# A change to a kernel

A Trainium2 kernel in Tile. Each change is traced through the code before it is run; then its result is given, and at the end why.

## The inputs

From the reference program:

~~~python
D_MODEL = 1024
BATCH = 1
SEQ = 4096
DEPTH = 1
D_HYENA = 768
D_LRU = 768
D_MIX = D_HYENA + D_LRU
N_HYENA_GROUPS = 12
N_LRU_HEADS = 12
LRU_HEAD_DIM = D_LRU // N_LRU_HEADS
D_IN = 4 * D_HYENA + 2 * D_LRU
HYENA_SHORT_CONV = 3
LRU_CONV = 4
FILTER_EMB_DIM = 33
FILTER_BANDS = (FILTER_EMB_DIM - 1) // 2
FILTER_HIDDEN = 64
FILTER_TARGET = 1e-2
FAST_DECAY_PCT = 0.3
SLOW_DECAY_PCT = 1.5
MIN_DECAY = math.log(FILTER_TARGET) / FAST_DECAY_PCT
MAX_DECAY = math.log(FILTER_TARGET) / SLOW_DECAY_PCT
LRU_C = 8.0
EPS = 1e-6
kernel_name = "hymba_hyena_rglru_bidir_block"
_drawn_inputs = setup_inputs
def setup_inputs(seed: int = 0) -> dict:
    key = jax.random.key(seed)
    ks = iter(jax.random.split(key, 40))
    f32 = jnp.float32
    def nrm(shape, scale):
        return jax.random.normal(next(ks), shape, f32) * scale
    x = jax.random.normal(next(ks), (BATCH, SEQ, D_MODEL), f32)
    a_c = jax.random.uniform(next(ks), (DEPTH, 2, D_LRU), f32, 0.9, 0.999)
    a_base = a_c ** (1.0 / LRU_C)
    lru_lam = jnp.log(a_base) - jnp.log1p(-a_base)
    return {
        "x": x,
        "norm_g": 1.0 + nrm((DEPTH, D_MODEL), 0.02),
        "w_in": nrm((DEPTH, D_MODEL, D_IN), D_MODEL ** -0.5),
        "hy_conv_w": nrm((DEPTH, HYENA_SHORT_CONV, 3 * D_HYENA), HYENA_SHORT_CONV ** -0.5),
        "hy_conv_b": nrm((DEPTH, 3 * D_HYENA), 0.02),
        "flt_w1": nrm((DEPTH, FILTER_EMB_DIM, FILTER_HIDDEN), FILTER_EMB_DIM ** -0.5),
        "flt_b1": nrm((DEPTH, FILTER_HIDDEN), 0.02),
        "flt_f1": 1.0 + nrm((DEPTH, FILTER_HIDDEN), 0.02),
        "flt_w2": nrm((DEPTH, FILTER_HIDDEN, FILTER_HIDDEN), FILTER_HIDDEN ** -0.5),
        "flt_b2": nrm((DEPTH, FILTER_HIDDEN), 0.02),
        "flt_f2": 1.0 + nrm((DEPTH, FILTER_HIDDEN), 0.02),
        "flt_w3": nrm((DEPTH, FILTER_HIDDEN, FILTER_HIDDEN), FILTER_HIDDEN ** -0.5),
        "flt_b3": nrm((DEPTH, FILTER_HIDDEN), 0.02),
        "flt_f3": 1.0 + nrm((DEPTH, FILTER_HIDDEN), 0.02),
        "flt_w4": nrm((DEPTH, FILTER_HIDDEN, 2 * D_HYENA), FILTER_HIDDEN ** -0.5),
        "hy_skip": nrm((DEPTH, D_HYENA), 0.5),
        "lru_conv_w": nrm((DEPTH, LRU_CONV, D_LRU), LRU_CONV ** -0.5),
        "lru_conv_b": nrm((DEPTH, D_LRU), 0.02),
        "lru_wa": nrm((DEPTH, 2, N_LRU_HEADS, LRU_HEAD_DIM, LRU_HEAD_DIM), LRU_HEAD_DIM ** -0.5),
        "lru_ba": nrm((DEPTH, 2, D_LRU), 0.02),
        "lru_wx": nrm((DEPTH, 2, N_LRU_HEADS, LRU_HEAD_DIM, LRU_HEAD_DIM), LRU_HEAD_DIM ** -0.5),
        "lru_bx": nrm((DEPTH, 2, D_LRU), 0.02),
        "lru_lam": lru_lam,
        "hy_out_g": 1.0 + nrm((DEPTH, D_HYENA), 0.02),
        "lru_out_g": 1.0 + nrm((DEPTH, D_LRU), 0.02),
        "w_out": nrm((DEPTH, D_MIX, D_MODEL), D_MIX ** -0.5),
        "final_g": 1.0 + nrm((D_MODEL,), 0.02),
    }
def setup_inputs(seed=0):
    import zlib
    import numpy as np
    out = dict(_drawn_inputs(seed))
    spreads = {}
    factors = {'norm_g': 3.19,
     'hy_conv_b': 4.44,
     'flt_b1': 8.0,
     'flt_f1': 8.0,
     'flt_b2': 8.0,
     'flt_f2': 8.0,
     'flt_b3': 8.0,
     'flt_f3': 64.0,
     'lru_ba': 25.488,
     'lru_bx': 23.331,
     'hy_out_g': 35.928,
     'lru_out_g': 33.237,
     'final_g': 7.85}
    for name, (base, spread) in spreads.items():
        noise = np.random.default_rng([zlib.crc32(name.encode()), seed]).standard_normal(out[name].shape)
        drawn = base * np.exp(spread * noise) if base else spread * noise
        out[name] = __import__('jax').numpy.asarray(drawn.astype(out[name].dtype))
    for name, factor in factors.items():
        out[name] = (out[name] * factor).astype(out[name].dtype)
    return out
~~~

## The kernel

This version passes the check below.

~~~python
import itertools
import math
from contextlib import ExitStack
import numpy as np
import concourse.bass as bass
import concourse.tile as tile
from concourse import mybir
from concourse.masks import make_identity
from concourse._compat import with_exitstack
F32 = mybir.dt.float32
F32R = mybir.dt.float32r
AF = mybir.ActivationFunctionType
ALU = mybir.AluOpType
PSUM = bass.MemoryType.PSUM
DRAM = bass.MemoryType.DRAM
P = 128
L = 4096
D = 1024
C = 768
CB = C // P
KT = D // P
TC = 512
NCH = L // TC
NX = 12
S3 = 0.85
AHEAD = 3
EPS = 1e-6
TWO_PI = 2.0 * math.pi
CW1 = 6.28125
CW2 = float(np.float32(np.floor((TWO_PI - CW1) * 2.0 ** 22) / 2.0 ** 22))
CW3 = float(np.float32(TWO_PI - CW1 - CW2))
MAGIC = 1.5 * 2.0 ** 23
PI_LO = 3.1415925
def shape_constants():
    f = np.float32
    t = np.linspace(0.0, 1.0, L, dtype=f)
    w = f(2.0 * math.pi / L) * np.arange(L, dtype=f)
    bands = np.linspace(1e-4, 15, 16, dtype=f)
    ang = (w[:, None] * bands[None, :]).astype(f).astype(np.float64)
    z = np.concatenate([t[:, None], np.cos(ang), -np.sin(ang)], 1).astype(f)
    zf = np.zeros((P, L), f)
    zf[:33] = z.T
    zf[64:97, 1:] = z[:0:-1].T
    tn = np.zeros((P, 64), f)
    tn[:64] = -t.reshape(64, 64)
    trev = np.ones(L, f)
    trev[1:] = t[:0:-1]
    tn[64:] = -trev.reshape(64, 64)
    lo, hi = math.log(1e-2) / 0.3, math.log(1e-2) / 1.5
    absd = np.abs(np.linspace(lo, hi, C, dtype=f))[None, :]
    pp = np.arange(128)[:, None].astype(np.float64)
    k1 = np.arange(64)[None, :].astype(np.float64)
    fa = np.zeros((128, 128))
    fa[:, :64] = np.cos(TWO_PI * pp * k1 / 128)
    fa[:, 64:] = -np.sin(TWO_PI * pp * k1 / 128)
    fa[:, 64] = np.cos(math.pi * pp[:, 0])
    j = np.arange(64)
    tb = np.zeros((128, 65, 128))
    ib = np.zeros((128, 65, 128))
    for k in range(65):
        th = TWO_PI * ((j[:, None] * (k + 128 * j[None, :])) % 8192) / 8192
        c, s = np.cos(th), np.sin(th)
        if k == 0 or k == 64:
            r = 0 if k == 0 else 64
            tb[r:r + 64, k, :64] = c
            tb[r:r + 64, k, 64:] = -s
        else:
            tb[:64, k, :64] = c
            tb[:64, k, 64:] = -s
            tb[64:, k, :64] = s
            tb[64:, k, 64:] = c
        wre = np.concatenate([c.T, s.T], 1)
        wim = np.concatenate([-s.T, c.T], 1)
        if k == 0:
            wre[:, 64:] = 0
            wim[:, 64:] = 0
        if k == 64:
            wre = np.concatenate([np.zeros((64, 64)), c.T], 1)
            wim = np.concatenate([np.zeros((64, 64)), -s.T], 1)
        ib[:64, k], ib[64:, k] = wre, wim
    p64 = np.arange(64)[None, :].astype(np.float64)
    kk = np.arange(64)[:, None].astype(np.float64)
    fi = np.zeros((128, 64))
    fi[:64] = 2 * np.cos(TWO_PI * kk * p64 / 128) / 8192
    fi[0] = 1.0 / 8192
    fi[64:] = -2 * np.sin(TWO_PI * kk * p64 / 128) / 8192
    fi[64] = np.cos(math.pi * p64[0]) / 8192
    return dict(c_zf=zf, c_tn=tn, c_absd=absd.astype(f), c_fa=fa.astype(f), c_tb=tb.astype(f),
                c_ib=ib.astype(f), c_fi=fi.astype(f))
@with_exitstack
def tile_hymba_block(ctx: ExitStack, tc: tile.TileContext, a: dict, out: bass.AP, dbg=None):
    nc = tc.nc
    dram = ctx.enter_context(tc.tile_pool(name="dram", bufs=1, space=DRAM))
    cst = ctx.enter_context(tc.tile_pool(name="cst", bufs=1))
    xs = [[dram.tile([P, 2, TC], F32, name=f"xs{n}_{kt}") for kt in range(KT)] for n in range(NCH)]
    xb_d = [dram.tile([P, L], F32, name=f"xbd{b}") for b in range(CB)]
    ut_d = dram.tile([L, C], F32, name="utd")
    x0_d = [dram.tile([P, L], F32, name=f"x0d{b}") for b in range(CB)]
    y_d = [[dram.tile([P, L], F32, name=f"yd{r}_{b}") for b in range(CB)] for r in range(2)]
    yf_d = [dram.tile([P, L], F32, name=f"yfd{b}") for b in range(CB)]
    s_d = [dram.tile([2, CB, P, TC], F32, name=f"sd{n}") for n in range(NCH)]
    ef_d = dram.tile([2, 64, 64, C], F32, name="efd")
    eu_d = dram.tile([2, 64, 64, C], F32, name="eud")
    ey_d = dram.tile([2, 64, 64, C], F32, name="eyd")
    ident = cst.tile([P, P], F32, name="ident")
    make_identity(nc, ident)
    ones = cst.tile([P, 1], F32, name="ones")
    nc.vector.memset(ones, 1.0)
    epsb = cst.tile([P, 1], F32, name="epsb")
    nc.vector.memset(epsb, EPS)
    rn = cst.tile([P, CB], F32, name="rn")
    main = ctx.enter_context(tc.tile_pool(name="main", bufs=1))
    psctx = ExitStack()
    pcfg = dict(pool=psctx.enter_context(tc.tile_pool(name="psa", bufs=1, space=PSUM)), mm=3, aux=2)
    right = ExitStack()
    xpool = right.enter_context(tc.tile_pool(name="xpool", bufs=1, side="right"))
    NW = 10
    def mm_ps():
        return pcfg["pool"].tile([P, TC], F32, name="mm", bufs=pcfg["mm"])
    def aux_ps():
        return pcfg["pool"].tile([P, 2, 512], F32, name="aux", bufs=pcfg["aux"])
    blocks = lambda ap: ap.rearrange("(b c) -> b c", c=P)
    rows2 = lambda ap: ap.rearrange("d (b c) -> (d b) c", c=P)
    groups = [
        [("ng", blocks(a["norm_g"][0]), 8), ("lcw", rows2(a["lru_conv_w"][0]), 24), ("lcb", blocks(a["lru_conv_b"][0]), 6),
         ("hcw", rows2(a["hy_conv_w"][0]), 54), ("hcb", blocks(a["hy_conv_b"][0]), 18)],
        [("ba", rows2(a["lru_ba"][0]), 12), ("bx", rows2(a["lru_bx"][0]), 12), ("lam", rows2(a["lru_lam"][0]), 12),
         ("hog", blocks(a["hy_out_g"][0]), 6), ("log", blocks(a["lru_out_g"][0]), 6)]
        + [(n, a["flt_" + n], 1) for n in ("b1", "f1", "b2", "f2", "b3", "f3")],
    ]
    par = {}
    def load_params(gi, eng):
        rows = cst.tile([P, P], F32, name="rows", bufs=2)
        nc.vector.memset(rows, 0.0)
        cols = cst.tile([P, P], F32, name=f"cols{gi}")
        r0 = 0
        for name, src, n in groups[gi]:
            w = src.shape[-1]
            for q in range(0, P, w):
                eng.dma_start(rows[r0:r0 + n, q:q + w], src)
            par[name] = (cols, r0)
            r0 += n
        ps = aux_ps()[:, 0, 0:P]
        nc.tensor.transpose(ps, rows, ident)
        nc.vector.tensor_copy(cols, ps)
    def prm(name, i):
        t, c0 = par[name]
        return t[:, c0 + i:c0 + i + 1]
    half_b = cst.tile([P, 24], F32, name="half_b")
    sp4 = cst.tile([P, 12], F32, name="sp4")
    nsp4 = cst.tile([P, 12], F32, name="nsp4")
    fb = cst.tile([P, 3], F32, name="fb")
    def derived_params():
        nc.vector.tensor_scalar(half_b, par["ba"][0][:, 0:24], 0.5, None, op0=ALU.mult)
        for li in range(3):
            nc.vector.tensor_tensor(fb[:, li:li + 1], prm(f"b{li + 1}", 0), prm(f"f{li + 1}", 0), ALU.mult)
        t = lambda n: cst.tile([P, 12], F32, name="sp_" + n)
        lam = par["lam"][0][:, par["lam"][1]:par["lam"][1] + 12]
        e = t("e")
        nc.scalar.activation(e, lam, AF.Abs)
        nc.scalar.activation(e, e, AF.Exp, scale=-1.0)
        s = t("s")
        nc.vector.tensor_scalar(s, e, 2.0, None, op0=ALU.add)
        nc.vector.reciprocal(s, s)
        nc.vector.tensor_tensor(s, e, s, ALU.mult)
        s2 = t("s2")
        nc.vector.tensor_tensor(s2, s, s, ALU.mult)
        acc = t("acc")
        nc.vector.memset(acc, 1.0 / 17)
        for k in range(15, 0, -2):
            nc.vector.tensor_tensor(acc, acc, s2, ALU.mult)
            nc.vector.tensor_scalar(acc, acc, 1.0 / k, None, op0=ALU.add)
        nc.vector.tensor_tensor(acc, acc, s, ALU.mult)
        nc.vector.tensor_scalar(e, lam, -1.0, 0.0, op0=ALU.mult, op1=ALU.max)
        nc.vector.scalar_tensor_tensor(acc, acc, 2.0, e, op0=ALU.mult, op1=ALU.add)
        nc.vector.tensor_scalar(sp4, acc, 4.0, None, op0=ALU.mult)
        nc.vector.tensor_scalar(nsp4, acc, -4.0, None, op0=ALU.mult)
    halo = cst.tile([P, 24, 3], F32, name="halo")
    nc.gpsimd.memset(halo, 0.0)
    def phase_x():
        tiles = []
        with tc.tile_pool(name="xp", bufs=1, side="right") as xp:
            for n in range(NCH):
                xt = [xp.tile([P, D], F32, name="xt", bufs=4) for _ in range(4)]
                ss = xp.tile([P, 4], F32, name="ss", bufs=2)
                for q in range(4):
                    t0 = n * TC + q * P
                    nc.sync.dma_start(xt[q], a["x"][0, t0:t0 + P, :])
                    sq = xp.tile([P, D], mybir.dt.bfloat16, name="sq", bufs=1)
                    nc.scalar.activation(sq, xt[q], AF.Square, accum_out=ss[:, q:q + 1])
                rt = xp.tile([P, 4], F32, name="rt", bufs=2)
                nc.scalar.activation(rt, ss, AF.Sqrt, bias=epsb, scale=1.0 / D)
                nc.vector.reciprocal(rt, rt)
                for q in range(4):
                    nc.vector.tensor_scalar(xt[q], xt[q], rt[:, q:q + 1], None, op0=ALU.mult)
                chunk = []
                for kt in range(0, KT, 2):
                    ps = aux_ps()
                    for h in range(2):
                        for q in range(4):
                            nc.tensor.transpose(ps[:, h, q * P:(q + 1) * P], xt[q][:, (kt + h) * P:(kt + h + 1) * P], ident)
                    for h in range(2):
                        g = prm("ng", kt + h)
                        x = xpool.tile([P, 2, TC], F32R, name="x", bufs=NX)
                        nc.scalar.activation(x[:, 0], ps[:, h], AF.Copy, scale=g)
                        nc.vector.scalar_tensor_tensor(x[:, 1], ps[:, h], g, x[:, 0].bitcast(F32),
                                                       op0=ALU.mult, op1=ALU.subtract)
                        nc.sync.dma_start(xs[n][kt + h], x.bitcast(F32))
                        chunk.append(x)
                yield n, chunk
    def load_x(n):
        chunk = []
        for kt in range(KT):
            x = xpool.tile([P, 2, TC], F32R, name="x", bufs=NX)
            nc.sync.dma_start(x.bitcast(F32), xs[n][kt])
            chunk.append(x)
        return chunk
    def load_w(e):
        stg = xpool.tile([P, KT, P], F32, name="s4", bufs=2)
        nc.sync.dma_start(stg, a["w_in"][0][:, e * P:(e + 1) * P].rearrange("(k p) e -> p k e", p=P))
        w = main.tile([P, 2, KT, P], F32R, name="w", bufs=NW)
        nc.vector.tensor_copy(w[:, 0], stg)
        nc.vector.tensor_tensor(w[:, 1], stg, w[:, 0].bitcast(F32), ALU.subtract)
        return w
    def inproj(es, chunks=None):
        get = lambda n: load_x(n) if chunks is None else next(chunks)[1]
        nxt = get(0)
        wt = {e: load_w(e) for e in es}
        for n in range(NCH):
            x = nxt
            for i, e in enumerate(es):
                if i == AHEAD and n + 1 < NCH:
                    nxt = get(n + 1)
                w = wt[e]
                ps = mm_ps()
                for kt in range(KT):
                    nc.tensor.matmul(ps, lhsT=w[:, 0, kt, :], rhs=x[kt][:, 0], start=kt == 0, stop=False)
                    nc.tensor.matmul(ps, lhsT=w[:, 0, kt, :], rhs=x[kt][:, 1], start=False, stop=False)
                    nc.tensor.matmul(ps, lhsT=w[:, 1, kt, :], rhs=x[kt][:, 0], start=False, stop=kt == KT - 1)
                consume(n, e, ps)
                yield
        if chunks is not None:
            for _ in chunks:
                pass
    def conv(n, hi, ps, w, b):
        K = len(w)
        last = n == NCH - 1
        R = xpool.tile([P, TC + 8], F32, name="raw", bufs=2)
        nc.gpsimd.tensor_copy(R[:, 0:K - 1], halo[:, hi, 0:K - 1])
        nc.scalar.activation(R[:, K - 1:K - 1 + TC], ps, AF.Copy)
        if last:
            nc.gpsimd.memset(R[:, K - 1 + TC:TC + 2 * K - 3], 0.0)
        else:
            nc.gpsimd.tensor_copy(halo[:, hi, 0:K - 1], R[:, TC:TC + K - 1])
        skip = K - 2 if n == 0 else 0
        N = TC + (K - 2 if last else 0)
        y = xpool.tile([P, TC + 8], F32, name="cv", bufs=3)
        nc.scalar.activation(y[:, :N], R[:, 0:N], AF.Identity, scale=w[0], bias=b)
        for k in range(1, K):
            nc.vector.scalar_tensor_tensor(y[:, :N], R[:, k:k + N], w[k], y[:, :N], op0=ALU.mult, op1=ALU.add)
        return y, skip, N, n * TC - (K - 2)
    def store_conv(res, dst):
        y, skip, N, t0 = res
        nc.sync.dma_start(dst[:, t0 + skip:t0 + N], y[:, skip:N])
    hold = {}
    def store_u(b, res):
        y, skip, N, t0 = res
        dst = ut_d[:, b * P:(b + 1) * P]
        ps = pcfg["pool"].tile([P, 4, P], F32, name="tp", bufs=1)
        for q in range(4):
            nc.tensor.transpose(ps[:, q, :], y[:, q * P:(q + 1) * P], ident)
        th = xpool.tile([P, 4, P], F32, name="ut", bufs=2)
        nc.scalar.activation(th, ps, AF.Copy)
        if skip:
            nc.sync.dma_start(dst[0:P - 1], th[1:, 0, :])
            nc.sync.dma_start(dst[P - 1:4 * P - 1].rearrange("(q t) c -> t q c", t=P), th[:, 1:, :])
        else:
            nc.sync.dma_start(dst[t0:t0 + TC].rearrange("(q t) c -> t q c", t=P), th)
        if N > TC:
            ps = pcfg["pool"].tile([P, 4, P], F32, name="tp", bufs=1)
            nc.tensor.transpose(ps[0:1, 0, :], y[:, TC:TC + 1], ident)
            th = xpool.tile([P, 4, P], F32, name="ut", bufs=2)
            nc.scalar.activation(th[0:1, 0], ps[0:1, 0], AF.Copy)
            nc.sync.dma_start(dst[L - 1:L], th[0:1, 0])
    def consume(n, e, ps):
        if 24 <= e < 30:
            i = e - 24
            store_conv(conv(n, 18 + i, ps, [prm("lcw", 6 * k + i) for k in range(4)], prm("lcb", i)), xb_d[i])
        elif e < 18:
            r = conv(n, e, ps, [prm("hcw", 18 * k + e) for k in range(3)], prm("hcb", e))
            if e < 6:
                hold[e] = r
            elif e < 12:
                store_conv(r, x0_d[e - 6])
            else:
                y, N = r[0], r[2]
                nc.vector.tensor_tensor(y[:, :N], y[:, :N], hold.pop(e - 12)[0][:, :N], ALU.mult)
                store_u(e - 12, r)
        else:
            g = xpool.tile([P, TC + 8], F32, name="cv", bufs=3)
            nc.scalar.activation(g[:, :TC], ps, AF.Silu)
            r, i = (0, e - 18) if e < 24 else (1, e - 30)
            nc.sync.dma_start(s_d[n][r, i], g[:, :TC])
    def phase_lru():
        T = 1024
        NT = L // T
        with tc.tile_pool(name="lru", bufs=1) as lp:
            for b in range(CB):
                wg = lp.tile([P, 4, P], F32, name="wg")
                nc.gpsimd.memset(wg, 0.0)
                for d in range(2):
                    for gi, nm in enumerate(("lru_wa", "lru_wx")):
                        for hh in range(2):
                            nc.sync.dma_start(wg[64 * hh:64 * hh + 64, 2 * d + gi, 64 * hh:64 * hh + 64],
                                              a[nm][0, d, 2 * b + hh])
                for d in range(2):
                    c = d * CB + b
                    col = lambda t: t[:, c:c + 1]
                    order = list(range(NT)) if d == 0 else list(range(NT - 1, -1, -1))
                    prev = None
                    for pair in (order[0:2], order[2:4]):
                        part = []
                        for n in pair:
                            sl = slice(n * T, (n + 1) * T)
                            xb = lp.tile([P, T], F32, name="xb", bufs=2)
                            nc.sync.dma_start(xb, xb_d[b][:, sl])
                            aa = lp.tile([P, T], F32, name="aa", bufs=3)
                            bb = lp.tile([P, T], F32, name="bb", bufs=3)
                            th = lp.tile([P, T], F32, name="th", bufs=2)
                            m2 = lp.tile([P, T], F32, name="m2", bufs=2)
                            for gi, t in enumerate((th, bb)):
                                ps = aux_ps()
                                for h in range(2):
                                    nc.tensor.matmul(ps[:, h], lhsT=wg[:, 2 * d + gi, :], rhs=xb[:, h * 512:(h + 1) * 512],
                                                     start=True, stop=True)
                                nc.scalar.activation(t, ps.rearrange("p h t -> p (h t)"), AF.Tanh, scale=0.5,
                                                     bias=half_b[:, 12 * gi + c:12 * gi + c + 1])
                            nc.scalar.activation(aa, th, AF.Exp, scale=col(nsp4), bias=col(nsp4))
                            nc.scalar.activation(th, th, AF.Tanh, scale=col(sp4), bias=col(sp4))
                            nc.vector.tensor_tensor(m2, aa, aa, ALU.mult)
                            nc.vector.scalar_tensor_tensor(m2, m2, 1.0, th, op0=ALU.add, op1=ALU.mult)
                            nc.vector.scalar_tensor_tensor(bb, bb, 1.0, xb, op0=ALU.add, op1=ALU.mult)
                            part.append((n, sl, aa, bb, m2))
                            yield
                        for _, _, _, _, m2 in part:
                            nc.scalar.activation(m2, m2, AF.Sqrt, scale=0.25)
                        for n, sl, aa, bb, m2 in part:
                            if n == order[0]:
                                f = 0 if d == 0 else T - 1
                                nc.vector.memset(m2[:, f:f + 1], 0.5)
                            nc.vector.tensor_tensor(bb, bb, m2, ALU.mult)
                            if d == 0:
                                ini = 0.0 if prev is None else prev[:, T - 1:T]
                                nc.vector.tensor_tensor_scan(bb, aa, bb, ini, op0=ALU.mult, op1=ALU.add)
                                nc.sync.dma_start(yf_d[b][:, sl], bb)
                            else:
                                hf = lp.tile([P, T], F32, name="hf", bufs=1)
                                nc.sync.dma_start(hf, yf_d[b][:, sl])
                                ini = 0.0 if prev is None else prev[:, 0:1]
                                nc.vector.tensor_tensor_scan(bb[:, ::-1], aa[:, ::-1], bb[:, ::-1], ini,
                                                             op0=ALU.mult, op1=ALU.add)
                                nc.vector.tensor_tensor(hf, hf, bb, ALU.add)
                                nc.sync.dma_start(y_d[1][b][:, sl], hf)
                            prev = bb
                        yield
    NH = 384
    def hv(t):
        return t[:, :, 0:NH]
    def cv2(t):
        return t.rearrange("p (h c) -> p h c", h=2)
    def phase_filter():
        with ExitStack() as st:
            hid = []
            for i in range(2):
                t = main.tile([P, 2, KT, P], F32R, name="w", bufs=NW).bitcast(F32).rearrange("p a b c -> p (a b c)")
                nc.sync.dma_start(t, a["c_zf"][:, i * 2048:(i + 1) * 2048])
                hid.append(t)
            yield
            with tc.tile_pool(name="flm", bufs=1) as fm:
                T = 1024
                for li, (nm, kk_) in enumerate((("w1", 33), ("w2", 64), ("w3", 64))):
                    wb = fm.tile([P, P], F32, name="b" + nm)
                    nc.vector.memset(wb, 0.0)
                    nc.sync.dma_start(wb[0:kk_, 0:64], a["flt_" + nm][0])
                    nc.sync.dma_start(wb[64:64 + kk_, 64:], a["flt_" + nm][0])
                    for n in range(L // T):
                        hc = hid[n // 2][:, n % 2 * T:(n % 2 + 1) * T]
                        ps = aux_ps()
                        for q in range(2):
                            nc.tensor.matmul(ps[:, q], lhsT=wb, rhs=hc[:, q * 512:(q + 1) * 512], start=True, stop=True)
                        ar = fm.tile([P, T], F32, name="ar", bufs=2)
                        nc.scalar.activation(ar, ps.rearrange("p h t -> p (h t)"), AF.Identity, scale=prm(f"f{li + 1}", 0),
                                             bias=fb[:, li:li + 1])
                        kk = fm.tile([P, T], F32, name="kk", bufs=2)
                        nc.vector.tensor_scalar(kk, ar, 1.0 / TWO_PI, MAGIC, op0=ALU.mult, op1=ALU.add)
                        nc.vector.tensor_scalar(kk, kk, MAGIC, None, op0=ALU.subtract)
                        for cw in (CW1, CW2, CW3):
                            nc.vector.scalar_tensor_tensor(ar, kk, -cw, ar, op0=ALU.mult, op1=ALU.add)
                        nc.vector.tensor_scalar(ar, ar, PI_LO, -PI_LO, op0=ALU.min, op1=ALU.max)
                        nc.scalar.activation(hc, ar, AF.Sin)
                        yield
                nc.vector.memset(hid[0][64:, 0:1], 0.0)
            fw = st.enter_context(tc.tile_pool(name="flt", bufs=1))
            w4 = fw.tile([P, C], F32, name="w4")
            nc.sync.dma_start(w4[0:64, :], a["flt_w4"][0, :, 0:C])
            nc.sync.dma_start(w4[64:, :], a["flt_w4"][0, :, C:2 * C])
            absd = fw.tile([P, C], F32, name="absd")
            nc.sync.dma_start(absd, a["c_absd"].partition_broadcast(P)[:, 0, :])
            tn = fw.tile([P, 64], F32, name="tn")
            nc.sync.dma_start(tn, a["c_tn"])
            fa = fw.tile([P, P], F32, name="fa")
            nc.sync.dma_start(fa, a["c_fa"])
            lhs = []
            for i in range(3):
                t = fw.tile([P, 2, 64], F32, name=f"lh{i}")
                nc.gpsimd.memset(t, 0.0)
                lhs.append(t)
            hv3 = [t.rearrange("k (p j) -> k p j", j=64) for t in hid]
            ev = ef_d.rearrange("r k j c -> (r k) j c")
            JB = 1
            kw = fw.tile([P, JB + 1, C], F32, name="kw", bufs=2)
            nc.vector.memset(kw[:, JB, :], 0.0)
            for grp in list(range(1, 64 // JB)) + [0]:
                for jj in range(JB):
                    j = grp * JB + jj
                    lh = lhs[j % 3]
                    for i in range(2):
                        for q in range(2):
                            nc.gpsimd.tensor_copy(lh[64 * i:64 * i + 64, i, 32 * q:32 * q + 32],
                                                  hv3[q][64 * i:64 * i + 64, :, j])
                    win = fw.tile([P, C], F32, name="win", bufs=2)
                    nc.scalar.activation(win, absd, AF.Exp, scale=tn[:, j:j + 1])
                    ps = aux_ps()
                    for h in range(2):
                        nc.tensor.matmul(ps[:, h, :NH], lhsT=lh.rearrange("k h p -> k (h p)"), rhs=w4[:, h * NH:(h + 1) * NH],
                                         start=True, stop=True)
                    nc.vector.tensor_tensor(cv2(kw[:, jj]), hv(ps), cv2(win), ALU.mult)
                kn = fw.tile([P, JB + 1, C], F32, name="kw", bufs=2)
                acc = kn[:, JB, :]
                nc.vector.tensor_reduce(acc, kw.rearrange("p j c -> p c j"), axis=mybir.AxisListType.X, op=ALU.add,
                                        apply_absolute_value=True)
                if grp == 0:
                    pn = aux_ps()[:, 0, 0:CB]
                    for b in range(CB):
                        nc.tensor.matmul(pn[:, b:b + 1], lhsT=acc[:, b * P:(b + 1) * P], rhs=ones, start=True, stop=True)
                    nc.vector.tensor_scalar(rn, pn, EPS, None, op0=ALU.add)
                    nc.vector.reciprocal(rn, rn)
                    skr = fw.tile([P, C], F32, name="win", bufs=2)[0:1]
                    nc.sync.dma_start(skr, a["hy_skip"])
                    pr = aux_ps()
                    for h in range(2):
                        nc.tensor.matmul(pr[0:1, h, :NH], lhsT=ones, rhs=acc[:, h * NH:(h + 1) * NH], start=True, stop=True)
                    nc.vector.scalar_tensor_tensor(cv2(skr), hv(pr)[0:1], EPS, cv2(skr), op0=ALU.add, op1=ALU.mult)
                    nc.vector.tensor_tensor(kw[0:1, 0, :], kw[0:1, 0, :], skr, ALU.add)
                stg = fw.tile([P, JB, C], F32, name="stg", bufs=2)
                for jj in range(JB):
                    ps = aux_ps()
                    for h in range(2):
                        nc.tensor.matmul(ps[:, h, :NH], lhsT=fa, rhs=kw[:, jj, h * NH:(h + 1) * NH], start=True, stop=True)
                    nc.scalar.activation(cv2(stg[:, jj]), hv(ps), AF.Copy)
                nc.sync.dma_start(ev[:, grp * JB:(grp + 1) * JB, :], stg)
                kw = kn
                yield 0.8
    def phase_u():
        JB = 2
        with tc.tile_pool(name="uu", bufs=1) as up:
            f0 = up.tile([P, P], F32, name="f0")
            nc.sync.dma_start(f0[0:64], a["c_fa"][0:64])
            nc.sync.dma_start(f0[64:], a["c_fa"][0:64])
            fu = up.tile([P, 2, P], F32R, name="fu")
            nc.vector.tensor_copy(fu[:, 0], f0)
            nc.vector.tensor_tensor(fu[:, 1], f0, fu[:, 0].bitcast(F32), ALU.subtract)
            ev = eu_d.rearrange("r k j c -> (r k) j c")
            uv = ut_d.rearrange("(p j) c -> p j c", j=64)
            for g in range(64 // JB):
                ui = up.tile([64, JB, C], F32, name="uin", bufs=3)
                nc.sync.dma_start(ui, uv[:, g * JB:(g + 1) * JB, :])
                t = up.tile([P, JB, C], F32R, name="ut", bufs=2)
                nc.vector.tensor_copy(t[0:64], ui)
                nc.vector.tensor_tensor(t[64:], ui, t[0:64].bitcast(F32), ALU.subtract)
                stg = up.tile([P, JB, C], F32, name="ustg", bufs=3)
                for j in range(JB):
                    ps = aux_ps()
                    for h in range(2):
                        for w in range(2):
                            nc.tensor.matmul(ps[:, h, :NH], lhsT=fu[:, w], rhs=t[:, j, h * NH:(h + 1) * NH],
                                             start=w == 0, stop=w == 1)
                    nc.scalar.activation(cv2(stg[:, j]), hv(ps), AF.Copy)
                nc.sync.dma_start(ev[:, g * JB:(g + 1) * JB, :], stg)
                yield 3.0
    sgn = cst.tile([P, 1], F32, name="sgn")
    nc.vector.memset(sgn[0:64], -1.0)
    nc.vector.memset(sgn[64:], 1.0)
    def phase_mid():
        with tc.tile_pool(name="mid", bufs=1) as mp:
            def load(src, s, name):
                t = mp.tile([P, C], F32, name=name, bufs=3)
                nc.sync.dma_start(t, src[:, s].rearrange("r j c -> r j c"))
                return t
            def tabs(k):
                r = []
                for nm in ("c_tb", "c_ib"):
                    t = mp.tile([P, P], F32, name=nm, bufs=3)
                    nc.sync.dma_start(t, a[nm][:, k, :])
                    r.append(t)
                return r
            def dft(w, t):
                ps = aux_ps()
                for h in range(2):
                    nc.tensor.matmul(ps[:, h, :NH], lhsT=w, rhs=t[:, h * NH:(h + 1) * NH], start=True, stop=True)
                return hv(ps)
            def spectrum(ef, eu, tb):
                ph = dft(tb, ef)
                ha = mp.tile([P, C], F32, name="ha", bufs=2)
                hb = mp.tile([P, C], F32, name="hb", bufs=2)
                nc.scalar.activation(cv2(ha)[0:64], ph[0:64], AF.Copy)
                nc.vector.tensor_copy(cv2(ha)[64:], ph[0:64])
                nc.scalar.activation(cv2(hb)[64:], ph[64:], AF.Copy)
                nc.scalar.activation(cv2(hb)[0:64], ph[64:], AF.Copy)
                pu = dft(tb, eu)
                us = mp.tile([P, C], F32, name="us", bufs=2)
                nc.scalar.activation(cv2(us)[0:64], pu[64:], AF.Copy)
                nc.vector.tensor_copy(cv2(us)[64:], pu[0:64])
                r = mp.tile([P, C], F32, name="r", bufs=2)
                nc.vector.tensor_tensor(cv2(r), pu, cv2(ha), ALU.mult)
                nc.gpsimd.tensor_tensor(us, us, hb, ALU.mult)
                nc.vector.scalar_tensor_tensor(r, us, sgn, r, op0=ALU.mult, op1=ALU.add)
                return r
            def inverse(terms, s):
                ps = aux_ps()
                for h in range(2):
                    for m, (w, t) in enumerate(terms):
                        nc.tensor.matmul(ps[:, h, :NH], lhsT=w, rhs=t[:, h * NH:(h + 1) * NH], start=m == 0,
                                         stop=m == len(terms) - 1)
                o = mp.tile([P, C], F32, name="o", bufs=2)
                nc.scalar.activation(cv2(o), hv(ps), AF.Copy)
                nc.sync.dma_start(ey_d[:, s].rearrange("r j c -> r j c"), o)
            pend = None
            for k in range(64):
                ef, eu = load(ef_d, k, "ef"), load(eu_d, k, "eu")
                terms = []
                for kk in ((0, 64) if k == 0 else (k,)):
                    tb, ib = tabs(kk)
                    terms.append((ib, spectrum(ef, eu, tb)))
                    yield 1.5
                if pend is not None:
                    inverse(*pend)
                yield 1.5
                pend = (terms, k)
            inverse(*pend)
    def phase_iy():
        JB = 16
        with tc.tile_pool(name="iy", bufs=1) as ip:
            fi = ip.tile([P, 64], F32, name="fi")
            nc.sync.dma_start(fi, a["c_fi"])
            ev = ey_d.rearrange("r k j c -> (r k) j c")
            for b in range(CB):
                y = ip.tile([P, L], F32, name="yh", bufs=2)
                nc.sync.dma_start(y, x0_d[b])
                for g in range(64 // JB):
                    ps = aux_ps().rearrange("p h (j q) -> p (h j) q", q=64)
                    for j in range(JB):
                        if j % 8 == 0:
                            e = ip.tile([P, 8, P], F32, name="e", bufs=5)
                            j0 = g * JB + j
                            nc.sync.dma_start(e, ev[:, j0:j0 + 8, b * P:(b + 1) * P])
                        nc.tensor.matmul(ps[:, j, :], lhsT=e[:, j % 8, :], rhs=fi, start=True, stop=True)
                    v = y.rearrange("c (p j) -> c p j", j=64)[:, :, g * JB:(g + 1) * JB]
                    nc.vector.scalar_tensor_tensor(v, ps.rearrange("c j p -> c p j"), rn[:, b:b + 1], v,
                                                   op0=ALU.mult, op1=ALU.mult)
                    yield 5.5
                nc.sync.dma_start(y_d[0][b], y)
    def phase_out():
        T = 256
        with tc.tile_pool(name="oa", bufs=1) as oa, tc.tile_pool(name="ob", bufs=1, side="right") as ob:
            gfin = ob.tile([P, D], F32, name="gfin")
            nc.sync.dma_start(gfin, a["final_g"].partition_broadcast(P))
            wos = []
            for i in range(2 * CB):
                stg = ob.tile([P, D], F32, name="ostg", bufs=2)
                nc.sync.dma_start(stg, a["w_out"][0, i * P:(i + 1) * P, :])
                g = prm("hog", i) if i < CB else prm("log", i - CB)
                w = (main.tile([P, 2, KT, P], F32R, name="w", bufs=NW) if i < NW
                     else ob.tile([P, 2, KT, P], F32R, name=f"w{i}")).rearrange("p h k e -> p h (k e)")
                nc.scalar.activation(w[:, 0], stg, AF.Copy, scale=g)
                nc.vector.scalar_tensor_tensor(w[:, 1], stg, g, w[:, 0].bitcast(F32), op0=ALU.mult, op1=ALU.subtract)
                wos.append(w)
            for m in range(L // T):
                os_ = []
                for q in range(2):
                    o = ob.tile([P, D], F32, name="o", bufs=4)
                    nc.sync.dma_start(o, a["x"][0, m * T + q * P:m * T + (q + 1) * P, :])
                    os_.append(o)
                for r in range(2):
                    S = oa.tile([P, CB, T], F32, name="S", bufs=2)
                    y = oa.tile([P, CB, T], F32, name="y", bufs=2)
                    t0 = m * T % TC
                    nc.sync.dma_start(S, s_d[m * T // TC][r].rearrange("i p t -> p i t")[:, :, t0:t0 + T])
                    for b in range(CB):
                        nc.sync.dma_start(y[:, b, :], y_d[r][b][:, m * T:(m + 1) * T])
                    nc.vector.tensor_tensor(S, S, y, ALU.mult)
                    nc.scalar.activation(y, y, AF.Square)
                    A = oa.tile([P, 2, CB, T], F32R, name="A", bufs=2)
                    nc.scalar.activation(A[:, 0], S, AF.Copy)
                    nc.vector.tensor_tensor(A[:, 1], S, A[:, 0].bitcast(F32), ALU.subtract)
                    sy = oa.tile([P, T], F32, name="sy", bufs=2)
                    nc.vector.tensor_reduce(sy, y.rearrange("p b t -> p t b"), axis=mybir.AxisListType.X, op=ALU.add)
                    pss = mm_ps()[:, 0:2]
                    for q in range(2):
                        nc.tensor.matmul(pss[:, q:q + 1], lhsT=sy[:, q * P:(q + 1) * P], rhs=ones, start=True, stop=True)
                    rr = ob.tile([P, 2], F32, name="rr", bufs=4)
                    nc.scalar.activation(rr, pss, AF.Sqrt, scale=1.0 / C, bias=epsb)
                    nc.vector.reciprocal(rr, rr)
                    for q in range(2):
                        ps = aux_ps()
                        for h in range(2):
                            sl = slice(h * 512, (h + 1) * 512)
                            for b in range(CB):
                                w = wos[r * CB + b]
                                ht, lt = A[:, 0, b, q * P:(q + 1) * P], A[:, 1, b, q * P:(q + 1) * P]
                                nc.tensor.matmul(ps[:, h], lhsT=ht, rhs=w[:, 0, sl], start=b == 0, stop=False)
                                nc.tensor.matmul(ps[:, h], lhsT=ht, rhs=w[:, 1, sl], start=False, stop=False)
                                nc.tensor.matmul(ps[:, h], lhsT=lt, rhs=w[:, 0, sl], start=False, stop=b == CB - 1)
                        o = os_[q]
                        nc.vector.scalar_tensor_tensor(o, ps.rearrange("p h c -> p (h c)"), rr[:, q:q + 1], o,
                                                       op0=ALU.mult, op1=ALU.add)
                for q in range(2):
                    o = os_[q]
                    sq = ob.tile([P, D], F32, name="osq", bufs=2)
                    fs = ob.tile([P, 1], F32, name="fs", bufs=4)
                    nc.scalar.activation(sq, o, AF.Square, accum_out=fs)
                    nc.scalar.activation(fs, fs, AF.Sqrt, scale=1.0 / D, bias=epsb)
                    nc.vector.reciprocal(fs, fs)
                    nc.vector.scalar_tensor_tensor(sq, o, fs, gfin, op0=ALU.mult, op1=ALU.mult)
                    nc.sync.dma_start(out[0, m * T + q * P:m * T + (q + 1) * P, :], sq)
    uvp = lambda i: [i, 12 + i]
    def weave(*streams):
        st = [[g, n, 0.0] for g, n in streams]
        while st:
            x = min(st, key=lambda v: v[2] / v[1])
            try:
                w = next(x[0])
                x[2] += 1.0 if w is None else w
            except StopIteration:
                st.remove(x)
    flt = phase_filter()
    p1 = inproj([24, 25, 26, 27, 28, 29] + uvp(0), phase_x())
    load_params(0, nc.gpsimd)
    for _ in range(4):
        next(p1)
    load_params(1, nc.sync)
    derived_params()
    next(flt)
    weave((itertools.islice(p1, 20), 20), (itertools.islice(flt, 12), 12))
    weave((p1, 40), (flt, 32 * 1.6))
    weave((inproj(uvp(1) + uvp(2) + uvp(3) + uvp(4) + uvp(5)), 80), (phase_lru(), 72))
    psctx.close()
    pcfg.update(pool=psctx.enter_context(tc.tile_pool(name="psb", bufs=1, space=PSUM)), mm=2, aux=3)
    weave((itertools.chain(inproj(list(range(6, 12)) + [18, 19, 20]), inproj([21, 22, 23] + list(range(30, 36)))), 144),
          (itertools.chain(phase_u(), phase_mid(), phase_iy()), (32 * 3.0 + 64 * 3.0 + 24 * 5.5) * S3))
    right.close()
    phase_out()
    psctx.close()
    if dbg:
        for name, dst in dbg.items():
            src = dict(x0=x0_d, xb=xb_d, yh=y_d[0], yl=y_d[1])[name]
            for b in range(CB):
                nc.sync.dma_start(dst[b * P:(b + 1) * P], src[b])
_INS = ['x', 'norm_g', 'w_in', 'hy_conv_w', 'hy_conv_b', 'flt_w1', 'flt_b1', 'flt_f1', 'flt_w2', 'flt_b2', 'flt_f2',
        'flt_w3', 'flt_b3', 'flt_f3', 'flt_w4', 'hy_skip', 'lru_conv_w', 'lru_conv_b', 'lru_wa', 'lru_ba', 'lru_wx',
        'lru_bx', 'lru_lam', 'hy_out_g', 'lru_out_g', 'w_out', 'final_g']
def kernel(**inputs):
    import concourse.bacc as _bacc
    from concourse.bass_utils import run_bass_kernel_spmd as _run
    nc = _bacc.Bacc("TRN2", target_bir_lowering=False, num_devices=1)
    arrays, args = {}, {}
    given = {name: np.ascontiguousarray(inputs[name]) for name in _INS}
    given.update(shape_constants())
    for name, v in given.items():
        arrays[f"in_{name}_dram"] = v
        args[name] = nc.dram_tensor(f"in_{name}_dram", v.shape, mybir.dt.from_np(v.dtype), kind="ExternalInput").ap()
    out = nc.dram_tensor("out_0_dram", (1, L, D), F32, kind="ExternalOutput").ap()
    with tile.TileContext(nc, schedule_with_timeline_sim=True) as tc:
        tile_hymba_block(tc, args, out)
    r = _run(nc, [arrays], core_ids=[0])
    return r.results[0]["out_0_dram"]
~~~

## The check

Each version is built for the chip and then run in the instruction-level simulator with its race detector on. The run must end, and the outputs must be finite and agree with the reference within bounds. A version can fail by a data race, a semaphore race, a deadlock, NaN or inf, wrong values, a read of memory that it has not written, or a refusal by the build. The simulator fills memory that was never written with NaN and refuses most reads of bytes that still belong to an earlier tile. Tile gives a tile its slot at its first write; tiles of one tag take their slots in the order in which the code first writes them, while other ready work may be reordered; a deadlock over slots is found when the kernel is built.

## Change 1, to the kernel above

~~~diff
--- before.py
+++ after.py
@@ -194,19 +194,16 @@
                 for q in range(4):
                     nc.vector.tensor_scalar(xt[q], xt[q], rt[:, q:q + 1], None, op0=ALU.mult)
                 chunk = []
-                for kt in range(0, KT, 2):
-                    ps = aux_ps()
-                    for h in range(2):
-                        for q in range(4):
-                            nc.tensor.transpose(ps[:, h, q * P:(q + 1) * P], xt[q][:, (kt + h) * P:(kt + h + 1) * P], ident)
-                    for h in range(2):
-                        g = prm("ng", kt + h)
-                        x = xpool.tile([P, 2, TC], F32R, name="x", bufs=NX)
-                        nc.scalar.activation(x[:, 0], ps[:, h], AF.Copy, scale=g)
-                        nc.vector.scalar_tensor_tensor(x[:, 1], ps[:, h], g, x[:, 0].bitcast(F32),
-                                                       op0=ALU.mult, op1=ALU.subtract)
-                        nc.sync.dma_start(xs[n][kt + h], x.bitcast(F32))
-                        chunk.append(x)
+                for kt in range(KT):
+                    ps = mm_ps()
+                    for q in range(4):
+                        nc.tensor.transpose(ps[:, q * P:(q + 1) * P], xt[q][:, kt * P:(kt + 1) * P], ident)
+                    g = prm("ng", kt)
+                    x = xpool.tile([P, 2, TC], F32R, name="x", bufs=NX)
+                    nc.scalar.activation(x[:, 0], ps, AF.Copy, scale=g)
+                    nc.vector.scalar_tensor_tensor(x[:, 1], ps, g, x[:, 0].bitcast(F32), op0=ALU.mult, op1=ALU.subtract)
+                    nc.sync.dma_start(xs[n][kt], x.bitcast(F32))
+                    chunk.append(x)
                 yield n, chunk
     def load_x(n):
         chunk = []
~~~

### Trace

**Step 1. The diff, in order.** There is one hunk, in `phase_x`.
- `for kt in range(0, KT, 2)` becomes `for kt in range(KT)`, and the inner `h` loops go.
- `ps = aux_ps()` (tag "aux", `[P, 2, 512]`, two banks, `bufs=2`) becomes `ps = mm_ps()` (tag "mm", `[P, TC]`, one bank, `bufs=pcfg["mm"]`, which is 3 in pool "psa").
- The transposes write `ps[:, q * P:(q + 1) * P]` from `xt[q][:, kt * P:(kt + 1) * P]`.
- The gain is `prm("ng", kt)`. The ScalarE and VectorE reads take `ps` whole. Tag "x" keeps `bufs=NX`, 12. The store goes to `xs[n][kt]`.

**Step 2. Indices and values.** Old index `kt + h` with kt in 0,2,4,6 and h in 0,1 gives 0..7. New `kt` gives 0..7.
- At kt=0, the transposes read `xt[q]` columns 0..127 and fill ps columns 0..511 over q=0..3.
- At kt=3 they read columns 384..511, and at kt=7 columns 896..1023, with gain column ng+7 and store `xs[n][7]`.
- All 512 columns of `ps` are written before the two reads, so no unwritten byte is read. `chunk` still ends with eight tiles in the order in which `x[kt]` is used. The values agree.

**Step 3. Operand legality and banks.** A `[P, 512]` fp32 tile is 2048 bytes per partition, one bank. Each transpose writes a 128-column fp32 slice of that bank. The Trainium skill's PSUM page says that `first_mm` clears written-bits over the bank and not data, so four transposes packed in one bank keep their results, as nothing accumulates there. `scalar_tensor_tensor` reads one PSUM input, `ps`, and one SBUF input, `x[:, 0]`, which the same page allows. The pool is 3 (mm) + 4 (aux) + 1 (tp) = 8 banks, unchanged by the hunk. Space closes.

**Step 4. Who else writes tag "mm" at that time?** In `inproj`, each output block has `ps = mm_ps()`, then 24 matmuls, then `consume(n, e, ps)`. `phase_x` runs inside the same generator, through `get = lambda n: ... next(chunks)[1]`. The order of first writes in tag "mm" is therefore set by where `get` is called:
- `nxt = get(0)` before the loop;
- `if i == AHEAD and n + 1 < NCH: nxt = get(n + 1)`, with AHEAD=3, ahead of that trip's `ps = mm_ps()`.

For `es` = [24..29, 0, 12], there are eight blocks, i=0..7. The order in tag "mm" is: 8 transposed tiles of chunk 0, then i=0,1,2 of n=0, then 8 transposed tiles of chunk 1, then i=3..7 of n=0, and so on.

**Step 5. First trip, chunk 0.** Is there any block at the start? Eight "mm" tiles pass through three slots. Each is freed by the ScalarE and VectorE reads, which need an "x" slot. Twelve "x" slots are free and eight are taken. Everything drains, and four "x" slots stay free. The gains come from `load_params(0, nc.gpsimd)`, which is called before the first `next(p1)`, so `par["ng"]` exists. This part goes through.

**Step 6. Blocks i=0,1,2 of n=0.** Each takes an "mm" slot, reads all eight `x[kt]` of chunk 0, and is freed by the ScalarE copy in `conv`: `nc.scalar.activation(R[:, K - 1:K - 1 + TC], ps, AF.Copy)`. The "raw" and "cv" tiles rotate through stores that do not depend on later matmuls. All three slots come back.

**Step 7. At i=3 of n=0, `get(1)`.** Do eight new "x" tiles fit beside chunk 0's eight? There are 12 slots and 8 are held, so kt=0..3 of chunk 1 take the last four. Their "mm" tiles are read and freed.

At kt=4, the transposes write an "mm" tile; the reader `nc.scalar.activation(x[:, 0], ps, AF.Copy, scale=g)` is the first write of the thirteenth "x" tile. It needs the slot of chunk 0's `x[0]`. That tile is last read by the matmuls of i=7 of n=0, `rhs=x[kt][:, 0]` and `rhs=x[kt][:, 1]`, since each of the eight blocks reads every `x[kt]`.

**Step 8. Can i=3..7 of n=0 run meanwhile?** Their `ps` is tag "mm", first written after chunk 1's kt=7 tile in code order, and tiles of one tag are first written in that order. The count of waiting "mm" tiles is:
- kt=4: slot taken, its readers wait for "x";
- kt=5: slot taken, likewise;
- kt=6: slot taken, likewise;
- kt=7: no fourth slot exists, so its first transpose waits for kt=4's release.

Block i=3 comes behind kt=7. The chain closes on itself: kt=7's "mm" slot waits for kt=4's readers, which wait for chunk 0's `x[0]`, which waits for i=3..7 of n=0, which wait behind kt=7 for an "mm" slot.

**Step 9. Can other ready work or reordering undo it?** Reordering moves ready instructions, but none in the cycle is ready. Filter work uses "aux", which holds no "mm" slot and frees no "x" tile. The stores to `xs` of chunk 0 do not release `x[0]` while matmuls i=3..7 still have to read it. No schedule escapes while the order within the tag holds.

**Step 10. What did the replaced lines do there?** With "aux", kt pairs (4,5) and (6,7) took two slots of two, which is all that chunk 1 still needed. The "mm" tiles of i=3..7 were in a separate tag and could proceed, which freed "x". The separation of tags is what the hunk removes; the three-slot tag now has to hold four blocked tiles plus the unblocking one.

**Step 11. Remaining places.** Later `inproj` calls use `load_x`, which takes no PSUM, and `phase_out` takes "mm" from pool "psb" after `psctx.close()`. Neither is touched by the hunk. No new data race appears, as Tile tracks the same reads and writes.

**Step 12. Weighing.** Values, space and operands hold. The cycle between tags "mm" and "x" at n=0, i=3 does not depend on timing, and slot deadlocks are found while the kernel is built, so it is met before any simulated instruction. The forecast is a deadlock.

Verdict before the run: it deadlocks (chance of passing: 4 in 100).

### Result

The version deadlocked.

~~~text
DeadlockException: Deadlock detected!
Tile xt_970 (needed by I-975, InstDMACopy from kernel.py::188) is waiting for a slot of tag 'xt' (without tag= or offset=, a tile's tag is its name) of pool 'xp' (bufs=4); all of that tag's slots are held by xt_449, xt_450, xt_451, xt_452.
Tile raw_723 (needed by I-724, InstTensorCopy from kernel.py::246) is waiting for a slot of tag 'raw' (without tag= or offset=, a tile's tag is its name) of pool 'xpool' (bufs=2); all of that tag's slots are held by raw_570, raw_668.
Tile x_514 (needed by I-515, InstActivation from kernel.py::203) is waiting for a slot of tag 'x' (without tag= or offset=, a tile's tag is its name) of pool 'xpool' (bufs=12); all of that tag's slots are held by x_237, x_246, x_255, x_264, x_273, x_282, x_291, x_300, x_478, x_487, x_496, x_505.
Tile mm_536 (needed by I-537, InstMatmult from kernel.py::200) is waiting for a slot of tag 'mm' (without tag= or offset=, a tile's tag is its name) of pool 'psa' (bufs=3); all of that tag's slots are held by mm_509, mm_518, mm_527.
Tile w_4756 (needed by I-4757, InstTensorCopy from kernel.py::219) is waiting for a slot of tag 'w' (without tag= or offset=, a tile's tag is its name) of pool 'main' (bufs=10); all of that tag's slots are held by w_306, w_311, w_316, w_321, w_326, w_331, w_336, w_341, w_4746, w_4751.
Tile s4_4764 (needed by I-4765, InstDMACopy from kernel.py::217) is waiting for a slot of tag 's4' (without tag= or offset=, a tile's tag is its name) of pool 'xpool' (bufs=2); all of that tag's slots are held by s4_4754, s4_4759.
If the tiles on a line above must be live at the same time, raise bufs= for their tag or give some of them another tag.
  line 680, in kernel: with tile.TileContext(nc, schedule_with_timeline_sim=True) as tc:
~~~

## Trying a fix

Step 8 found this cycle: mm_509, mm_518 and mm_527 are kt=4..6 of chunk 1, mm_536 is kt=7, and x_514 waits while x_237 to x_300 hold chunk 0. The transposes need a one-bank tag that the unblocking matmuls do not use.

~~~diff
--- before.py
+++ after.py
@@ -196,5 +196,5 @@
                 chunk = []
                 for kt in range(KT):
-                    ps = mm_ps()
+                    ps = pcfg["pool"].tile([P, TC], F32, name="tp", bufs=1)
                     for q in range(4):
                         nc.tensor.transpose(ps[:, q * P:(q + 1) * P], xt[q][:, kt * P:(kt + 1) * P], ident)
~~~

Blocks i=3..7 of n=0 now find "mm" free, so their matmuls release chunk 0's "x" tiles while kt=4 waits in "tp". The new risk is `store_u`, which shares that single slot: it queues behind kt=7 but follows block i=7's matmuls, so it closes no cycle. "tp" stays one bank, and the pool stays 3 + 4 + 1 = 8 banks. Four "cv" or "raw" waits look harmless, since block i=7's `conv` needs no "tp". Chance of passing: 92 in 100.

The patched version passed the check.

The run confirms that the build no longer deadlocks and that the version passes the check; it was not run on a chip. The patch cures the fault for the check. It gives up the three rotating "mm" slots: transposes now pass through one "tp" slot, shared with `store_u`. The count in the forecast's "Four "cv" or "raw" waits" is unsupported: the only message printed, that of the version before the patch, names one "raw" wait and no "cv" wait, and the patched build reported no deadlock.

## Why change 1 failed

The deciding rule, that tiles of one tag are first written in code order, comes from the check's statement. Before the change, `aux_ps()` protected this prefetch: the pairs (4,5) and (6,7) waited in two slots of their own, and no product of `inproj` stood behind them.

On a chip. The build stops while the instructions are being ordered, so no program exists and nothing reaches a chip.

The trace in hindsight. The trace's forecast of a deadlock was right, by the true cause; steps 7 and 8 decided it.

Step 6 is false in a detail: "The "raw" and "cv" tiles rotate through stores". Tile `R` is never stored; it is released by the ScalarE, GpSimd and VectorE reads in `conv`, and of the two only "cv" tiles go to stores. The conclusion for i=0..2 is unaffected.

The 8-bank sum of step 3 and the two "aux" pairs of step 10 recount correctly. The result settles step 9's question: no other work freed the cycle. Step 11's claim of no new race could not be tested by a build that stopped; the patched version, with the same transposes in tag "tp", passed with the race detector on.

To carry over. When a prefetching producer's PSUM tiles move into the tag that its consumers also use, count how many of them can wait for a free slot of the tile they are copied into: if they fill the tag ahead of the consumer that must free that slot, the build deadlocks.
